# A change to a kernel

A Trainium2 kernel in raw Bass. Each change is traced through the code before it is run; then its result is given, and at the end why.

## The inputs

From the reference program:

~~~python
D_MODEL = 1024
BATCH = 1
SEQ = 256
DEPTH = 2
N_MEM = 256
HEAD_DIM = 64
MIX_WIDTH = D_MODEL
MEM_HEADS = 4
MEM_WIDTH = MEM_HEADS * HEAD_DIM
MAIN_WIDTH = MIX_WIDTH - MEM_WIDTH
SB_HEADS = MAIN_WIDTH // HEAD_DIM
CONV_WIDTH = 3
D_FF = -(-8 * D_MODEL // (3 * 256)) * 256
N_A_LAYERS = DEPTH // 2
N_B_LAYERS = DEPTH - N_A_LAYERS
BLOCK_Q = 128
EPS = 1e-6
CHUNK = 64
N_META = 16
Q_BLOCK = 128
N_MIXERS = 3
NEG_INF = -1e30
REL_BUCKETS = 32
REL_MAX_DIST = 128
REL_HEADS = 16
D_FF_2 = 2816
A_HEADS = 8
A_HD = 64
A_VD = 2 * A_HD
B_HEADS = 16
B_Q_RANK = 256
B_KV_RANK = 256
B_VD = 64
IDX_HEADS = 8
IDX_DIM = 64
TOPK_MAX = 256
C_Q_HEADS = 16
C_KV_HEADS = 2
C_GROUP = C_Q_HEADS // C_KV_HEADS
C_HD = 64
WINDOW = 128
WINDOW_CHUNKS = -(-WINDOW // CHUNK)
C_BEHIND = WINDOW_CHUNKS * CHUNK
_drawn_inputs = setup_inputs
def setup_inputs(seed=0):
    out = dict(first_inputs(seed))
    for name, value in second_inputs(seed + 1).items():
        if name != "x":
            out[name + "_2"] = value
    return out
def setup_inputs(seed=0):
    import zlib
    import numpy as np
    out = dict(_drawn_inputs(seed))
    spreads = {}
    factors = {'kv_norm': 2.742, 'mem_norm': 5.979, 'b_q_norm_2': 8.0}
    for name, (base, spread) in spreads.items():
        noise = np.random.default_rng([zlib.crc32(name.encode()), seed]).standard_normal(out[name].shape)
        drawn = base * np.exp(spread * noise) if base else spread * noise
        out[name] = __import__('jax').numpy.asarray(drawn.astype(out[name].dtype))
    for name, factor in factors.items():
        out[name] = (out[name] * factor).astype(out[name].dtype)
    return out
~~~

## The kernel

This version passes the check below. Parts that the changes do not touch are left out, as marked.

~~~python
from contextlib import ExitStack
import numpy as np
import concourse.bass as bass
from concourse import mybir
F32 = mybir.dt.float32
F32R = mybir.dt.float32r
ACT = mybir.ActivationFunctionType
ALU = mybir.AluOpType
AX = mybir.AxisListType
P = 128
D = 1024
KT = D // P
SEQ = 256
META = 16
TOK = META + SEQ
REAL = slice(META, TOK)
ALL = slice(0, TOK)
F = 2816
# ... lines 19 to 22 left out
MEM = 256
# ... lines 24 to 28 left out
SLOT = 3 * KT * P
# ... lines 30 to 32 left out
COL_A, COL_B, COL_M = slice(0, KEYS_A), slice(KEYS_A, KEYS_A + TOK), slice(KEYS_A + TOK, KEYS_A + TOK + META)
LOG = KEYS_A + TOK + META
LOGB = KEYS_A + TOK
KEY_TILES = (slice(0, META), QA, QB)
# ... lines 37 to 47 left out
        self.name, self.count, self.dmas, self.size, self.first = name, count, dmas, size, None
class Chunks:
    def __init__(self, stages):
        self.stages, self.at, self.landed = stages, [], []
        total = [0, 0]
        for st in stages:
# ... lines 54 to 60 stand in the diff
    triple = KT * P * 3
    names = [("mem0", 2, 3, triple), ("conv", MT, 3, triple), ("wo0", 4, 2, 2 * KT * P),
             ("up0", FT, 2, 2 * KT * P), ("down0", KT, 1, F),
             ("mem1", 2, 3, triple), ("stick", MT, 3, triple), ("wo1", 4, 2, 2 * KT * P),
# ... lines 65 to 73 left out
def two_blocks(nc, A, out):
    st, chunks = plan()
    ctx = ExitStack()
    def sb(name, shape, dt=F32, where=ctx):
        return where.enter_context(nc.sbuf_tensor(name, shape, dt))
    def sem(name):
        return ctx.enter_context(nc.semaphore(name))
    with ctx:
# ... lines 82 to 84 left out
        raw = [sb(f"raw{s}", [P, SLOT]) for s in range(2)]
        w_hi = [sb(f"w_hi{s}", [P, SLOT], F32R) for s in range(2)]
        w_lo = [sb(f"w_lo{s}", [P, SLOT], F32R) for s in range(2)]
        rstd, lnv, ssq, sq = sb("rstd", [P, TOK]), sb("lnv", [P, TOK]), sb("ssq", [P, TOK]), sb("sq", [P, 2, TOK])
        ident, ones, halves, tri = (sb(n, [P, P]) for n in ("ident", "ones", "halves", "tri"))
        eps, gains, small = sb("eps", [P, 1]), sb("gains", [P, P + KT]), sb("small", [P, 4])
# ... lines 91 to 93 left out
        with ExitStack() as one:
# ... lines 95 to 100 left out
            with ExitStack() as ph:
                xin, memin = sb("xin", [P, 2, D], F32, ph), sb("memin", [P, 2, D], F32, ph)
                metain = sb("metain", [META, D], F32, ph)
                vecs, vecs2 = sb("vecs", [P, P], F32, ph), sb("vecs2", [4, P], F32, ph)
            with ExitStack() as ph:
                qkv = sb("qkv", [P, 2, 3, SEQ], F32, ph)
                cu, cy = sb("cu", [P, 2, SEQ + 2], F32, ph), sb("cy", [P, 2, SEQ], F32, ph)
                vn, pm, ptm = sb("vn", [P, 2, P], F32, ph), sb("pm", [P, 4, MEM], F32, ph), sb("ptm", [P, 2, 2 * SEQ], F32, ph)
# ... lines 109 to 115 stand in the diff
            act2_hi, act2_lo = sb("act2_hi", [P, FT, TOK], F32R, ph), sb("act2_lo", [P, FT, TOK], F32R, ph)
            gate2, up2 = sb("gate2", [P, 2, TOK], F32, ph), sb("up2", [P, 2, TOK], F32, ph)
        with ExitStack() as ph:
            aqkv = sb("aqkv", [P, 2, 3, TOK], F32, ph)
# ... lines 120 to 147 left out
        bank = ctx.enter_context(nc.psum_tensor("bank", [P, 8, 512], F32))
        scratch = nc.dram_tensor("bias_rows", [HEADS, SPAN], F32, kind="Internal").ap()
        skewed = nc.dram_tensor("bias_copies", [P, HEADS, SPAN], F32, kind="Internal").ap()
        landed = [sem(f"landed{s}") for s in range(2)]
        head_ready, rest_ready = sem("head_ready"), sem("rest_ready")
# ... lines 153 to 158 stand in the diff
        mem_in = [sem(f"mem_in{half}") for half in range(2)]
        rb_in, rows_built, rows_stored, rows_copied = (sem(n) for n in ("rb_in", "rows_built", "rows_stored", "rows_copied"))
        uv_in, bias_cleared, bias_in, bias_ready = sem("uv_in"), sem("bias_cleared"), sem("bias_in"), sem("bias_ready")
        ident_ready, consts, causal_ready = sem("ident_ready"), sem("consts"), sem("causal_ready")
        vecs_turned, gains_ready, meta_turned = sem("vecs_turned"), sem("gains_ready"), sem("meta_turned")
        turned, meta_hi, input_ready = sem("turned"), sem("meta_hi"), sem("input_ready")
        lam_dots, lam_exp = sem("lam_dots"), sem("lam_exp")
        sq_ready, ssq_ready, xg_hi_ready, xg_ready = sem("sq_ready"), sem("ssq_ready"), sem("xg_hi_ready"), sem("xg_ready")
        stats_done, ln_done, rstd_ready = sem("stats_done"), sem("ln_done"), sem("rstd_ready")
        gate_ready, silu_ready = sem("gate_ready"), sem("silu_ready")
        act_full, act_hi_ready, act_ready = sem("act_full"), sem("act_hi_ready"), sem("act_ready")
        y_full, y_hi_ready, y_ready = sem("y_full"), sem("y_hi_ready"), sem("y_ready")
        v_turned, v_ready, o_done = sem("v_turned"), sem("v_ready"), sem("o_done")
        m_scores, m_max, m_exp, m_probs = sem("m_scores"), sem("m_max"), sem("m_exp"), sem("m_probs")
        m_turned, m_pt = sem("m_turned"), sem("m_pt")
        s_scores, s_masked, s_log, s_soft = sem("s_scores"), sem("s_masked"), sem("s_log"), sem("s_soft")
        s_tails, s_loga, s_probs = sem("s_tails"), sem("s_loga"), sem("s_probs")
        a_sq, a_sums, a_rms, a_qk, a_vt, a_v = (sem(n) for n in ("a_sq", "a_sums", "a_rms", "a_qk", "a_vt", "a_v"))
        a_logits, a_max, a_exp, a_pd, a_turned, a_pt = (sem(n) for n in ("a_logits", "a_max", "a_exp", "a_pd", "a_turned", "a_pt"))
        a_o, a_osq, a_osum, a_orms, a_oy = (sem(n) for n in ("a_o", "a_osq", "a_osum", "a_orms", "a_oy"))
        i_cqs, i_cq_sum, i_rcq, i_cq, i_cq_hi, i_cq_ready = (sem(n) for n in ("i_cqs", "i_cq_sum", "i_rcq", "i_cq", "i_cq_hi", "i_cq_ready"))
# ... lines 180 to 187 left out
        prep_cols = [slice(0, MEM)] + [REAL] * 5 + [ALL] * 5 + [REAL]
# ... lines 189 to 195 left out
        def width(c):
            return c.stop - c.start
# ... lines 198 to 212 left out
        def mem_exps(q):
            return bank[:, 4 + q // 2, (q % 2) * MEM:(q % 2 + 1) * MEM]
        soft_tail = bank[:, 4:6, 0:384]
# ... lines 216 to 222 stand in the diff
                self.prep = feeds - 1
                self.hi, self.lo, self.gate, self.up, self.act_cols = hi, lo, gate, up, act_cols
                self.ups, self.downs = st[f"up{n}"], st[f"down{n}"]
# ... lines 226 to 255 left out
        def _(sp):
            def tiles(w, lo=0, hi=None):
                w = w if hi is None else w[:, lo:hi]
                return w.rearrange("(k p) (j n) -> p k j n", p=P, n=P)
            def pick(v, j):
                return v[:, :, j, :] if isinstance(j, int) else v[:, :, bass.ds(j, 1), :].rearrange("p k a n -> p k (a n)")
            def part(s, q, n=KT * P):
                return raw[s][:, q * n:(q + 1) * n].rearrange("p (k n) -> p k n", n=P)
            def free(stage, c):
                g = stage.first + c
                if not isinstance(g, int) or g >= 2:
                    sp.wait_ge(rest_ready, g - 1)
            def load(stage, c, s, *sources):
                slot = (stage.first + s) % 2
                free(stage, c)
                for q, src in enumerate(sources):
# ... lines 272 to 280 stand in the diff
                    load(outs[n][0], c, c % 2, pick(v, 2 * c), pick(v, 2 * c + 1))
            def feed_forward(f, gate, up, down, beside=None):
                for first, last, also in ((0, 8, beside), (8, FT // 2, None)):
# ... lines 284 to 289 left out
                with sp.Fori(0, KT // 2) as i:
                    for s in range(2):
                        slot = (f.downs.first + s) % 2
                        free(f.downs, 2 * i + s)
                        sp.dma_start(raw[slot][:, 0:F].rearrange("p (k n) -> p k n", n=P),
                                     pick(v, 2 * i + s)).then_inc(landed[slot], 16)
            def x_input():
                sp.dma_start(xin[:, :, :], A["x"][0].rearrange("(t p) n -> p t n", p=P)).then_inc(x_in, 16)
            def other_vectors():
                for w, r in ((A["ffn_norm"], G_FFN), (A["final_norm"], G_FINAL), (A["ln_ffn1_2"], G_FFN1), (A["ln_mix_2"], G_LNMIX),
                             (A["ln_ffn2_2"], G_FFN2), (A["conv_w"][0], G_CONV), (A["b_latent_norm_2"][0], G_LATENT), (A["b_q_norm_2"][0], G_BQ)):
                    src = rows_of(w)
# ... lines 302 to 367 left out
        def _(gp):
            steps = [0]
            def settle(ins):
                steps[0] += 1
                ins.then_inc(g_step, 1)
                gp.wait_ge(g_step, steps[0])
            def split(g, a, b):
                slot, t = g % 2, slice(a, b)
                gp.wait_ge(head_ready, g + 1)
                return gp.tensor_tensor(w_lo[slot][:, t], raw[slot][:, t], w_hi[slot][:, t].bitcast(F32), ALU.subtract)
# ... lines 378 to 386 left out
            settle(gp.memset(halves[0:HD, 0:HD], 1.0))
            settle(gp.memset(halves[HD:P, HD:P], 1.0))
            settle(gp.memset(vis[0:HD, META + HD:KEYS_A], NEG))
# ... lines 390 to 404 stand in the diff
                    with gp.Fori(0, KT // 2) as i:
                        for s in range(2):
                            sum_squares(e, 2 * i + s, s)
            def input_sums():
                clear_ssq(5)
# ... lines 410 to 427 stand in the diff
            gp.dma_start(rbT[:, :], A["rel_bias_2"].rearrange("b h -> h b"), allow_slow_non_contiguous=True).then_inc(rb_in, 16)
            gp.wait_ge(rb_in, 16)
            for a, b, bucket in BUCKETS:
# ... lines 431 to 434 left out
            def feed_forward(f):
                with gp.Fori(0, FT // 2) as i:
                    for s in range(2):
# ... lines 438 to 443 left out
                        gp.tensor_tensor(tile(f.lo, c, f.act_cols), up, tile(f.hi, c, f.act_cols).bitcast(F32),
                                         ALU.subtract).then_inc(act_ready, 1)
# ... lines 446 to 521 left out
        def _(act):
            steps = [0]
            def settle(ins):
                steps[0] += 1
                ins.then_inc(a_step, 1)
                act.wait_ge(a_step, steps[0])
            def tables(name):
                act.preload_act_table_set(name)
            def split(stage, pair, s):
                g, slot = stage.first + 2 * pair + s, (stage.first + s) % 2
                act.wait_ge(landed[slot], landed_at(stage, pair, s))
                if not isinstance(g, int) or g >= 2:
                    act.wait_ge(weights_used, g - 1)
                act.activation(w_hi[slot][:, 0:stage.size], raw[slot][:, 0:stage.size], ACT.Copy).then_inc(head_ready, 1)
            def split_ahead(g):
# ... lines 537 to 549 stand in the diff
                    if t == len(prep_targets[e]) - 1:
                        ins.then_inc(xg_hi_ready, 1)
            def prepare(e, d, s, src):
                square(e, d, s, src)
                gained(e, d, src)
            def inverse_rms(e):
                c = prep_cols[e]
                act.wait_ge(stats_done, e + 1)
                act.activation(lnv[:, c], stats_bank(e), ACT.Ln, bias=eps[:, 0:1], scale=1.0 / D).then_inc(ln_done, 1)
                act.wait_ge(ln_done, e + 1)
                act.activation(rstd_m[:, c] if e == 0 else rstd[:, c], lnv[:, c], ACT.Exp, scale=-0.5).then_inc(rstd_ready, 1)
            def y_head(n, d, c, src):
                act.activation(y_hi[:, d, c], src, ACT.Copy).then_inc(y_hi_ready, 1)
            def tile_ahead(stage):
                g, (_, pair, s) = stage.first + 2, place(stage.first + 2)
                act.wait_ge(landed[g % 2], landed_at(stage, pair, s))
                act.wait_ge(weights_used, g - 3)
                act.activation(w_hi[g % 2][:, AHEAD], raw[g % 2][:, 0:KT * P], ACT.Copy).then_inc(tile_head, 1)
            for w, r in ((A["mix_norm"], G_MIX), (A["kv_norm"], G_KV), (A["mem_norm"], G_MEM)):
# ... lines 569 to 592 stand in the diff
            def mem_chain(u):
                act.wait_ge(m_max, u + 1)
                for q in range(4):
                    exps = mem_exps(q)
# ... lines 597 to 600 left out
                act.activation(ptm[:, :, :], bank[:, 6:8, :], ACT.Copy).then_inc(m_pt, 1)
            def split_first_tile(g):
                act.wait_ge(landed[g % 2], chunks.landed[g])
                act.wait_ge(weights_used, g - 1)
                act.activation(w_hi[g % 2][:, 0:KT * P], raw[g % 2][:, 0:KT * P], ACT.Copy).then_inc(stick_head, 1)
            def split_others(g):
                t = slice(KT * P, place(g)[0].size)
                act.activation(w_hi[g % 2][:, t], raw[g % 2][:, t], ACT.Copy).then_inc(head_ready, 1)
            def stick_chain(u):
# ... lines 610 to 612 left out
                act.activation(soft_tail, sl[:, :, :], ACT.Ln, bias=ones[:, 0:1]).then_inc(s_log, 1)
# ... lines 614 to 617 left out
            def pair_end(n, d):
                act.wait_ge(o_done, n + 1)
                act.activation(y_hi[:, d, REAL], bank[:, 3, 0:SEQ], ACT.Copy).then_inc(y_hi_ready, 1)
            def first_mixers(layer):
                m = st[f"mem{layer}"]
                for c in range(2 + MT):
                    if layer and c >= 2:
                        split_first_tile(m.first + c + 2)
# ... lines 626 to 632 stand in the diff
                        pair_end(attends("mem", 2 * layer + c), 6 + c)
                    elif layer:
                        stick_chain(c - 2)
                        if c == MT + 1:
                            tile_ahead(st["wo1"])
                        pair_end(attends("stick", c - 2), c - 2)
                    else:
                        act.wait_ge(y_full, c - 1)
                        act.activation(y_hi[:, c - 2, REAL], cy[:, c % 2, :], ACT.Copy).then_inc(y_hi_ready, 1)
                if not layer:
                    tile_ahead(st["wo0"])
            def diff_mixer():
                first = st["diff"].first
                def head_of_output(b):
                    act.wait_ge(a_oy, b + 1)
                    act.activation(y_hi[:, b, :], oy[:, :], ACT.Copy).then_inc(y_hi_ready, 1)
# ... lines 649 to 717 left out
            def values(n):
                act.wait_ge(i_vb, n + 1)
                k, half = width(KEY_TILES[n // 2]), n % 2
# ... lines 721 to 761 left out
            def second_tile(stage):
                g, t = stage.first + 2, slice(KT * P, 2 * KT * P)
                act.wait_ge(weights_used, g - 1)
                act.activation(w_hi[g % 2][:, t], raw[g % 2][:, t], ACT.Copy).then_inc(head_ready, 1)
            def out_projection(n):
                stage, e, c, _ = outs[n]
                for i in range(4):
# ... lines 769 to 774 left out
                    for d in (2 * i, 2 * i + 1):
                        if i < 3:
                            prepare(e, d, d % 2, x[:, d, c])
                        else:
                            gained(e, d, x[:, d, c])
# ... lines 780 to 786 stand in the diff
            def input_rms():
                act.wait_ge(stats_done, 6)
                act.activation(lnv[:, REAL], stats_bank(5), ACT.Ln, bias=eps[:, 0:1], scale=1.0 / D).then_inc(ln_done, 1)
                act.wait_ge(ln_done, 6)
                act.activation(final_rstd[:, REAL], lnv[:, REAL], ACT.Exp, scale=-0.5).then_inc(rstd_ready, 1)
                act.wait_ge(input_ready, 1)
                act.activation(lnv[:, :], input_ssq, ACT.Ln, bias=eps[:, 0:1], scale=1.0 / D).then_inc(ln_done, 1)
                act.wait_ge(ln_done, 7)
                act.activation(rstd[:, :], lnv[:, :], ACT.Exp, scale=-0.5).then_inc(rstd_ready, 1)
            def feed_forward(f):
# ... lines 797 to 803 left out
                def split_halves():
                    slot, n = downs.first % 2, F // 2
                    act.wait_ge(landed[slot], landed_at(downs, 0, 0))
# ... lines 807 to 867 left out
        def _(v):
            steps = [0]
            def settle(ins):
                steps[0] += 1
                ins.then_inc(v_step, 1)
                v.wait_ge(v_step, steps[0])
            def split(stage, pair, s):
                g, slot, n = stage.first + 2 * pair + s, (stage.first + s) % 2, stage.size
                v.wait_ge(head_ready, g + 1)
                v.tensor_tensor(w_lo[slot][:, 0:n], raw[slot][:, 0:n], w_hi[slot][:, 0:n].bitcast(F32), ALU.subtract).then_inc(rest_ready, 1)
# ... lines 878 to 880 left out
            def prepare(e, d, s, src):
                if prep_targets[e]:
                    v.wait_ge(xg_hi_ready, xg_first[e] + (d // 2 * 2 + 2 if e < 2 else d + 1))
                for t, (hi, lo, gain, cols) in enumerate(prep_targets[e]):
                    ins = v.scalar_tensor_tensor(out=tile(lo, d, cols), in0=src, scalar=column(gains, gain + d),
                                                 in1=tile(hi, d, cols).bitcast(F32), op0=ALU.mult, op1=ALU.subtract)
                    if t == len(prep_targets[e]) - 1:
                        ins.then_inc(xg_ready, 1)
            def tile_ahead(n):
                slot = (outs[n][0].first + 2) % 2
                v.wait_ge(tile_head, (3, 4, 6, 7)[n])
                v.tensor_tensor(w_lo[slot][:, AHEAD], raw[slot][:, 0:KT * P], w_hi[slot][:, AHEAD].bitcast(F32),
                                ALU.subtract).then_inc(tile_rest, 1)
            def first_tile_of(g):
                t = slice(0, KT * P)
                v.wait_ge(head_ready, g + 1)
                v.tensor_tensor(w_lo[g % 2][:, t], raw[g % 2][:, t], w_hi[g % 2][:, t].bitcast(F32), ALU.subtract).then_inc(tile_rest, 1)
# ... lines 898 to 928 stand in the diff
            def lambda_ends():
                v.wait_ge(lam_exp, 1)
                settle(v.tensor_tensor(lam[:, :], edots[:, 0:1], edots[:, 1:2], ALU.subtract))
                settle(v.tensor_scalar(lam[:, :], lam[:, :], 0.8 - 0.6, -1.0, ALU.add, ALU.mult))
# ... lines 933 to 942 left out
            def mem_chain(u, take, split_next):
                v.wait_ge(m_scores, u + 1)
                v.tensor_reduce(nm1[:, :], bank[:, 4:6, :].rearrange("p e (t m) -> p (e t) m", m=MEM), AX.X, ALU.max, negate=True).then_inc(m_max, 1)
# ... lines 946 to 980 left out
            def first_mixers(layer, e):
                m, main = st[f"mem{layer}"], st["stick" if layer else "conv"]
                y0 = KT * layer
                v.wait_ge(rstd_ready, e + 1 if layer else 1)
                if not layer:
                    v.memset(cu[:, :, 0:2], 0.0)
                def take_part(u, p):
                    if u < 2:
                        factor, scale = (rstd_m[:, :], None) if p < 2 else (rstd[:, REAL], HD ** -0.5)
                        take(m, u, p, qkv[:, u % 2, (1, 2, 0)[p], :], bank[:, p, 0:SEQ], factor, scale)
                    elif u < 2 + MT:
                        take(main, u - 2, p, qkv[:, u % 2, p, :], bank[:, p, 0:SEQ], rstd[:, REAL])
# ... lines 993 to 1001 stand in the diff
                    def split_next():
                        if c + 2 not in SHARED[layer]:
                            if c + 1 in SHARED[layer] or not layer and c == 0:
                                v.wait_ge(rest_ready, m.first + c + 2)
# ... lines 1006 to 1013 stand in the diff
                        if c == MT + 1:
                            tile_ahead(1)
                        pair_end(y0 + c, c - 2)
                    else:
# ... lines 1018 to 1023 left out
                        v.tensor_tensor(y_lo[:, c - 2, REAL], cy[:, c % 2, :], y_hi[:, c - 2, REAL].bitcast(F32), ALU.subtract).then_inc(y_ready, 1)
# ... lines 1025 to 1027 left out
            def diff_mixer():
                stage = st["diff"]
                tiles = tuple(enumerate((COL_A, COL_B, COL_M)))
                v.wait_ge(rstd_ready, 8)
# ... lines 1032 to 1085 left out
            def index():
# ... lines 1087 to 1119 left out
                tiles = tuple(enumerate((COL_A, COL_B)))
# ... lines 1121 to 1140 left out
            def pick_mixer():
                index()
                first = st["uq"].first
                tiles = [(t, col, e) for t, col in enumerate((COL_A, COL_B)) for e in range(2)]
                for i in range(2, 11):
# ... lines 1146 to 1170 left out
                    if b >= 0:
                        v.wait_ge(y_hi_ready, 3 * KT + b + 1)
                        v.tensor_tensor(y_lo[:, b, REAL], bank[:, 2, HD:HD + SEQ], y_hi[:, b, REAL].bitcast(F32),
                                        ALU.subtract).then_inc(y_ready, 1)
# ... lines 1175 to 1177 left out
            def second_tile(n):
                g, t = outs[n][0].first + 2, slice(KT * P, 2 * KT * P)
                v.wait_ge(head_ready, g + 1)
                v.wait_ge(rest_ready, g)
                v.tensor_tensor(w_lo[g % 2][:, t], raw[g % 2][:, t], w_hi[g % 2][:, t].bitcast(F32), ALU.subtract).then_inc(rest_ready, 1)
            def out_projection(n):
                stage, e, c, _ = outs[n]
                for i in range(4):
# ... lines 1186 to 1189 left out
                        second_tile(n)
                    elif i < 3:
                        split_ahead(stage.first + i)
# ... lines 1193 to 1199 stand in the diff
                v.wait_ge(stats_done, 7)
                v.wait_ge(rstd_ready, 6)
                settle(v.tensor_tensor(input_ssq, stats_bank(6), final_rstd, ALU.mult))
                v.tensor_tensor(input_ssq, input_ssq, final_rstd, ALU.mult).then_inc(input_ready, 1)
                first_tile_of(st["up2"].first + 2)
            def feed_forward(f, before_last=None):
# ... lines 1206 to 1209 left out
                v.wait_ge(rstd_ready, f.prep + 1)
# ... lines 1211 to 1214 left out
                def split_halves():
                    slot, half = downs.first % 2, F // 2
# ... lines 1217 to 1261 left out
                down(KT - 2, 0, lambda: split_ahead(downs.first + KT - 2))
                if before_last:
                    before_last()
# ... lines 1265 to 1270 stand in the diff
            first_mixers(1, 3)
            out_projection(1)
            feed_forward(ffns[1])
# ... lines 1274 to 1286 left out
        def _(pe):
            mm = pe.matmul
            def product(to, slot, at, moving, cols, order=range(KT), before=None, start=True, stop=True):
                hi, lo = moving
                for i, k in enumerate(order):
                    if before:
                        before(i, k)
                    w = slice(at + k * P, at + (k + 1) * P)
                    mm(to, lhsT=w_hi[slot][:, w], rhs=hi[:, k, cols], start=start and i == 0, stop=False)
# ... lines 1296 to 1311 stand in the diff
                mm(stats_bank(6)[:, REAL], lhsT=ones[:, :], rhs=gated_ssq, start=True, stop=True).then_inc(stats_done, 1)
            def turn(to, src, rows=P):
                return pe.transpose(out=to, in_=src, identity=ident[0:rows, 0:rows])
            pe.wait_ge(ident_ready, 1)
            for _ in range(12):
# ... lines 1317 to 1340 stand in the diff
                for d in range(KT):
                    ins = turn(bank[:, 5, d * META:(d + 1) * META], metain[:, d * P:(d + 1) * P], META)
                ins.then_inc(meta_turned, 1)
            def half(e):
# ... lines 1345 to 1400 left out
                    ins.then_inc(o_done, 1)
                return [scores, lambda: turn_values(g, q), tails, outputs]
            def mixer_part(stage, u, p, moving, cols, before=None, tiles=range(KT)):
# ... lines 1404 to 1409 stand in the diff
                    if g:
                        pe.wait_ge(drained, g)
                elif n not in (0, 8, 16):
                    pe.wait_ge(parts_read, 2 * n - 1 + p)
                ins = product(bank[:, p, 0:width(cols)], g % 2, p * KT * P, moving, cols, tiles, before, 0 in tiles, KT - 1 in tiles)
                if KT - 1 in tiles:
                    ins.then_inc(parts if p < 2 else weights_used, 1)
            def first_mixers(layer, e):
                m, main = st[f"mem{layer}"], st["stick" if layer else "conv"]
                mems, own, shared = ((mg_hi, mg_lo), slice(0, MEM)), (xg, REAL), ((kv_hi, kv_lo), slice(0, SEQ))
                steps = [None] * 4
                for u in range(3 + MT):
                    g, n = m.first + u, KT * layer + u
                    for p in range(3):
# ... lines 1424 to 1443 stand in the diff
                            early(layer, 3)
                    if u < 2:
                        steps = mem_steps(2 * layer + u, g, u % 2, mixer_order(m, u), n)
                    else:
                        steps = stick_steps(u - 2, g, u % 2, mixer_order(main, u - 2), n) if layer and u < 2 + MT else [None] * 4
            def diff_steps(h):
                q = h % 2
                def sums():
# ... lines 1452 to 1493 left out
            def diff_mixer():
                stage, steps = st["diff"], [diff_steps(h) for h in range(8)]
                for i in range(8):
                    def part(p, tiles=range(KT)):
                        mixer_part(stage, i, p, xg, ALL, operand(7) if i == 0 and p == 0 else None, tiles)
                        if i == 0 and p == 0:
                            stats(7)
                    sums, turn_values, logits, _, _, _ = steps[i - 1] if i else [None] * 6
# ... lines 1502 to 1506 left out
                sums, turn_values, logits, turn_probs, outputs, out_sums = steps[7]
# ... lines 1508 to 1600 left out
            def pick_steps(c):
                def logits():
# ... lines 1603 to 1609 left out
                    for e in range(2):
                        for t, col in enumerate((COL_A, COL_B)):
                            for r in range(2):
                                ins = mm(bank[:, 3 + e, col], lhsT=queries(c)[:, 2 * e + r, t * P:(t + 1) * P], rhs=kk[:, r, 0:width(col)],
                                         start=r == 0, stop=r == 1)
                                if e == late:
# ... lines 1616 to 1619 left out
                                    sums = mm(bank[:, 5, 384 + n:385 + n], lhsT=qs[:, n // 2 * 2, n % 2 * P:(n % 2 + 1) * P], rhs=ones[:, 0:1],
# ... lines 1621 to 1797 left out
~~~

## The check

Each version is built for the chip and then run in the instruction-level simulator with its race detector on. The run must end, and the outputs must be finite and agree with the reference within bounds. A version can fail by a data race, a semaphore race, a deadlock, NaN or inf, wrong values, a read of memory that it has not written, or a refusal by the build. The simulator fills memory that was never written with NaN and refuses most reads of bytes that still belong to an earlier tile.

## Change 1, to the kernel above

~~~diff
--- before.py
+++ after.py
@@ -54,7 +54,7 @@
             st.first = len(self.at)
             for i in range(st.count):
                 g = len(self.at)
-                total[g % 2] += 16 * st.dmas
+                total[g % 2] += 16 * st.dmas if g else 0
                 self.at.append((st, i))
                 self.landed.append(total[g % 2])
 def plan():
@@ -109,7 +109,9 @@
                 nm1, sm1, rs1 = (sb(n, [P, 4], F32, ph) for n in ("nm1", "sm1", "rs1"))
                 zm, sl, spl = (sb(n, [P, 2, 384], F32, ph) for n in ("zm", "sl", "spl"))
                 causal = sb("causal", [P, 384], F32, ph)
-                first_sq = sb("first_sq", [P, KT, SEQ], F32, ph)
+                row_sq = sb("row_sq", [P, 2, D], F32, ph)
+                row_sums, row_sum = sb("row_sums", [P, 2, 2], F32, ph), sb("row_sum", [P, 2], F32, ph)
+                diag = sb("diag", [P, 2, 2, P], F32, ph)
                 rbT, brow = sb("rbT", [HEADS, 32], F32, ph), sb("brow", [HEADS, SPAN], F32, ph)
         bias = sb("bias", [P, HEADS, LOG])
         with ExitStack() as ph:
@@ -153,6 +155,10 @@
         half_head, half_rest = sem("half_head"), sem("half_rest")
         tile_head, tile_rest = sem("tile_head"), sem("tile_rest")
         stick_head = sem("stick_head")
+        first_in = [sem(f"first_in{q}") for q in range(3)]
+        second_head, second_rest = sem("second_head"), sem("second_rest")
+        rows_summed, diag_ready = sem("rows_summed"), sem("diag_ready")
+        x_copied, others_read = sem("x_copied"), sem("others_read")
         weights_used, drained = sem("weights_used"), sem("drained")
         parts, parts_read = sem("parts"), sem("parts_read")
         x_in, meta_in, vec_first, vec_in = (sem(n) for n in ("x_in", "meta_in", "vec_first", "vec_in"))
@@ -216,7 +222,11 @@
         def input_tile(n):
             return bank[:, n // 2, (n % 2) * SEQ:(n % 2 + 1) * SEQ]
         def stats_bank(e):
-            return bank[:, {0: 3, 6: 6}.get(e, 7), 0:width(prep_cols[e])]
+            if e == 0:
+                return bank[:, 7, MEM:2 * MEM]
+            return bank[:, {1: 3, 6: 6}.get(e, 7), 0:width(prep_cols[e])]
+        def summed(e):
+            return KT * (e - 2)
         class FeedForward:
             def __init__(self, n, cols, feeds, scale, hi, lo, gate, up, act_cols):
                 self.n, self.cols, self.feeds, self.scale = n, cols, feeds, scale
@@ -272,9 +282,13 @@
                     sp.dma_start(part(slot, q), src).then_inc(landed[slot], 16)
             def mixer(stage, *columns):
                 for c in range(stage.count):
-                    load(stage, c, c % 2, *(pick(v, j + c) for v, j in columns))
-                    if stage is st["mem0"]:
-                        (x_input if c == 0 else other_vectors)()
+                    if c or stage is not st["mem0"]:
+                        load(stage, c, c % 2, *(pick(v, j + c) for v, j in columns))
+                        continue
+                    for q, (v, j) in enumerate(columns):
+                        sp.dma_start(part(0, q), pick(v, j)).then_inc(first_in[q], 16)
+                        if q < 2:
+                            (x_input, other_vectors)[q]()
             def out_projection(n, w):
                 v = tiles(w)
                 for c in range(4):
@@ -390,15 +404,14 @@
             settle(gp.memset(vis[0:HD, KEYS_A + TOK - HD:LOGB], NEG))
             gp.sem_inc(consts, 1)
             def clear_ssq(e):
-                if e:
-                    gp.wait_ge(stats_done, e)
+                gp.wait_ge(stats_done, e)
                 settle(gp.memset(ssq[:, :], 0.0))
-            def sum_squares(e, d, s, squares=None):
-                n, c = KT * e + d, prep_cols[e]
+            def sum_squares(e, d, s):
+                n, c = summed(e) + d, prep_cols[e]
                 gp.wait_ge(sq_ready, n + 1)
                 if not isinstance(n, int) or n >= 1:
                     gp.wait_ge(ssq_ready, n)
-                gp.tensor_tensor(ssq[:, c], ssq[:, c], sq[:, s, c] if squares is None else squares, ALU.add).then_inc(ssq_ready, 1)
+                gp.tensor_tensor(ssq[:, c], ssq[:, c], sq[:, s, c], ALU.add).then_inc(ssq_ready, 1)
             def sums(e):
                 if e < PREPS:
                     clear_ssq(e)
@@ -410,18 +423,14 @@
                 settle(gp.memset(gated_ssq, 0.0))
                 with gp.Fori(0, KT // 2) as i:
                     for s in range(2):
-                        n = 5 * KT + 2 * (2 * i + s)
+                        n = summed(5) + 2 * (2 * i + s)
                         gp.wait_ge(sq_ready, n + 1)
                         gp.wait_ge(ssq_ready, n)
                         gp.tensor_tensor(ssq[:, REAL], ssq[:, REAL], sq[:, s, REAL], ALU.add).then_inc(ssq_ready, 1)
                         gp.wait_ge(sq_ready, n + 2)
                         gp.tensor_tensor(gated_ssq, gated_ssq, gated_sq[:, s, :], ALU.add).then_inc(ssq_ready, 1)
-            for e in range(2):
-                clear_ssq(e)
-                for d in range(KT):
-                    sum_squares(e, d, d % 2, first_sq[:, d, :])
             n = KT * P
-            gp.wait_ge(rest_ready, 1)
+            split(0, 2 * n, 3 * n).then_inc(rest_ready, 1)
             split(1, n, 2 * n)
             gp.wait_ge(tile_rest, first_tiles(st["mem0"], 1))
             split(1, 2 * n, 3 * n).then_inc(rest_ready, 1)
@@ -537,13 +546,10 @@
                 if g + 2 < len(chunks.at):
                     split(*place(g + 2))
             def square(e, d, s, src):
-                n = KT * e + d
-                if e >= 2:
+                n = summed(e) + d
+                if not isinstance(n, int) or n >= 2:
                     act.wait_ge(ssq_ready, n - 1)
-                elif e == 1:
-                    act.wait_ge(ssq_ready, d + 1)
-                squares = sq[:, s, prep_cols[e]] if e >= 2 else first_sq[:, d, :]
-                act.activation(squares, src, ACT.Square).then_inc(sq_ready, 1)
+                act.activation(sq[:, s, prep_cols[e]], src, ACT.Square).then_inc(sq_ready, 1)
             def gained(e, d, src):
                 for t, (hi, _, gain, c) in enumerate(prep_targets[e]):
                     ins = act.activation(tile(hi, d, c), src, ACT.Copy, scale=column(gains, gain + d))
@@ -569,24 +575,41 @@
                 src = rows_of(w)
                 act.dma_start(vecs[r:r + src.shape[0], :], src).then_inc(vec_first, 16)
             tables("natural_log_exp_and_others")
+            def first_tile_head(q, signal):
+                t = slice(q * KT * P, (q + 1) * KT * P)
+                act.wait_ge(first_in[q], 16)
+                act.activation(w_hi[0][:, t], raw[0][:, t], ACT.Copy).then_inc(signal, 1)
+            for half in range(2):
+                c = slice(half * (D // 2), (half + 1) * (D // 2))
+                act.wait_ge(mem_in[half], 16)
+                for t in range(2):
+                    act.activation(row_sq[:, t, c], memin[:, t, c], ACT.Square, accum_out=row_sums[:, half, t:t + 1]).then_inc(rows_summed, 1)
             act.wait_ge(gains_ready, 1)
             act.wait_ge(consts, 1)
-            def split_first(g):
-                act.wait_ge(landed[g], chunks.landed[g])
-                for a, b, signal in ((0, 1, tile_head), (1, 3, head_ready)):
-                    t = slice(a * KT * P, b * KT * P)
-                    act.activation(w_hi[g][:, t], raw[g][:, t], ACT.Copy).then_inc(signal, 1)
             for d in range(KT):
                 act.wait_ge(turned, d // 2 + 1)
-                prepare(0, d, d % 2, input_tile(d))
-            split_first(0)
+                gained(0, d, input_tile(d))
+                if d == KT // 2 - 1:
+                    first_tile_head(0, tile_head)
+            inverse_rms(0)
+            first_tile_head(1, second_head)
+            act.wait_ge(x_in, 16)
+            act.wait_ge(rows_summed, 4)
+            for t in range(2):
+                act.activation(row_sq[:, t, :], xin[:, t, :], ACT.Square, accum_out=row_sum[:, t:t + 1]).then_inc(rows_summed, 1)
             for d in range(KT):
                 act.wait_ge(turned, (KT + d) // 2 + 1)
-                prepare(1, d, d % 2, input_tile(KT + d))
-                if d == KT // 2:
-                    inverse_rms(0)
-            split_first(1)
+                gained(1, d, input_tile(KT + d))
+            first_tile_head(2, head_ready)
+            for d in (0, 1, 6, 7):
+                act.wait_ge(xg_ready, KT + d // 2 * 2 + 2)
+                ins = act.activation(x[:, d, REAL], input_tile(KT + d), ACT.Copy)
+            ins.then_inc(x_copied, 1)
             inverse_rms(1)
+            act.wait_ge(landed[1], chunks.landed[1])
+            for a, b, signal in ((0, 1, tile_head), (1, 3, head_ready)):
+                t = slice(a * KT * P, b * KT * P)
+                act.activation(w_hi[1][:, t], raw[1][:, t], ACT.Copy).then_inc(signal, 1)
             def values_turned(n):
                 act.wait_ge(v_turned, n + 1)
                 act.activation(vn[:, :, :], bank[:, 6, 0:2 * P].rearrange("p (a b) -> p a b", b=P), ACT.Copy).then_inc(v_ready, 1)
@@ -626,7 +649,7 @@
                     else:
                         split_ahead(m.first + c)
                     if c < 2:
-                        if not layer and c == 0:
+                        if not layer and c == 1:
                             act.wait_ge(lam_dots, 1)
                             act.activation(edots[:, :], dots[:, :], ACT.Exp).then_inc(lam_exp, 1)
                         mem_chain(2 * layer + c)
@@ -780,7 +803,7 @@
                 split_ahead(stage.first + 3)
             def prepare_input(d, s):
                 src = tile(x, d, REAL)
-                act.wait_ge(ssq_ready, 5 * KT + 2 * d - 2)
+                act.wait_ge(ssq_ready, summed(5) + 2 * d - 2)
                 act.activation(sq[:, s, REAL], src, ACT.Square).then_inc(sq_ready, 1)
                 act.activation(gated_sq[:, s, :], src, ACT.Square, scale=column(gains, G_FINAL + d)).then_inc(sq_ready, 1)
                 act.activation(tile(xg_hi, d, REAL), src, ACT.Copy, scale=column(gains, G_REBASE + d)).then_inc(xg_hi_ready, 1)
@@ -898,31 +921,46 @@
             v.wait_ge(vecs_turned, 1)
             v.tensor_copy(gains[:, 0:G_FIRST], bank[:, 7, 0:G_FIRST]).then_inc(gains_ready, 1)
             v.wait_ge(gains_ready, 1)
-            for d in range(KT):
-                prepare(0, d, d % 2, input_tile(d))
             first_tile = slice(0, KT * P)
             def split_first_tile(g):
                 v.wait_ge(tile_head, g + 1)
                 v.tensor_tensor(w_lo[g][:, first_tile], raw[g][:, first_tile], w_hi[g][:, first_tile].bitcast(F32),
                                 ALU.subtract).then_inc(tile_rest, 1)
+            def spread(e, sums):
+                for t in range(2):
+                    ins = v.tensor_scalar(diag[:, e, t, :], ident[:, :], sums[:, t:t + 1], None, ALU.mult)
+                ins.then_inc(diag_ready, 1)
+            v.wait_ge(rows_summed, 4)
+            settle(v.tensor_tensor(row_sums[:, 0, :], row_sums[:, 0, :], row_sums[:, 1, :], ALU.add))
+            spread(0, row_sums[:, 0, :])
+            for d in range(KT // 2):
+                prepare(0, d, d % 2, input_tile(d))
             split_first_tile(0)
-            v.wait_ge(head_ready, 1)
-            others = slice(KT * P, 3 * KT * P)
-            v.tensor_tensor(w_lo[0][:, others], raw[0][:, others], w_hi[0][:, others].bitcast(F32), ALU.subtract).then_inc(rest_ready, 1)
+            for d in range(KT // 2, KT):
+                prepare(0, d, d % 2, input_tile(d))
+            second_tile_of = slice(KT * P, 2 * KT * P)
+            v.wait_ge(second_head, 1)
+            v.tensor_tensor(w_lo[0][:, second_tile_of], raw[0][:, second_tile_of], w_hi[0][:, second_tile_of].bitcast(F32),
+                            ALU.subtract).then_inc(second_rest, 1)
+            v.wait_ge(rows_summed, 6)
+            spread(1, row_sum)
             for d in range(KT):
-                v.wait_ge(xg_hi_ready, KT + d // 2 * 2 + 2)
-                v.tensor_copy(x[:, d, REAL], input_tile(KT + d))
                 prepare(1, d, d % 2, input_tile(KT + d))
-            split_first_tile(1)
-            def other_inputs():
+            def copy_x():
+                for d in range(2, 6):
+                    ins = v.tensor_copy(x[:, d, REAL], input_tile(KT + d))
+                ins.then_inc(x_copied, 1)
+            def copy_others():
                 v.wait_ge(vecs_turned, 2)
                 v.tensor_copy(gains[:, G_FIRST:P], bank[:, 6, G_FIRST:P])
-                settle(v.tensor_copy(small[:, 0:3], bank[:, 6, P:P + 3]))
+                v.tensor_copy(small[:, 0:3], bank[:, 6, P:P + 3])
+                v.wait_ge(meta_turned, 1)
+                settle(v.tensor_copy(x[:, :, 0:META], bank[:, 5, 0:KT * META].rearrange("p (d m) -> p d m", m=META)))
+                v.sem_inc(others_read, 1)
+            def other_inputs():
                 v.tensor_scalar(small[:, 0:1], small[:, 0:1], 0.8, None, ALU.mult)
                 v.tensor_tensor(gains[:, G_REBASE:G_REBASE + KT], gains[:, G_FINAL:G_FINAL + KT], gains[:, G_FFN1:G_FFN1 + KT], ALU.mult)
                 v.tensor_scalar(small[:, 1:2], small[:, 1:2], HD ** -0.5, None, ALU.mult).then_inc(gains_ready, 1)
-                v.wait_ge(meta_turned, 1)
-                v.tensor_copy(x[:, :, 0:META], bank[:, 5, 0:KT * META].rearrange("p (d m) -> p d m", m=META))
                 v.tensor_tensor(lprod[:, 0, :], lamb[:, 0, :], lamb[:, 1, :], ALU.mult)
                 settle(v.tensor_tensor(lprod[:, 1, :], lamb[:, 2, :], lamb[:, 3, :], ALU.mult))
                 v.tensor_reduce(dots[:, :], lprod[:, :, :], AX.X, ALU.add).then_inc(lam_dots, 1)
@@ -993,9 +1031,12 @@
                 take_part(0, 0)
                 take_part(0, 1)
                 if not layer:
-                    other_inputs()
+                    copy_x()
                 v.wait_ge(rstd_ready, e + 1)
                 take_part(0, 2)
+                if not layer:
+                    copy_others()
+                    split_first_tile(1)
                 for c in range(2 + MT):
                     def next_part(p):
                         take_part(c + 1, p)
@@ -1006,8 +1047,8 @@
                             split_ahead(m.first + c)
                     if c < 2:
                         mem_chain(2 * layer + c, next_part, split_next)
-                        if not layer and c == 0:
-                            lambda_ends()
+                        if not layer:
+                            (other_inputs if c == 0 else lambda_ends)()
                         pair_end(y0 + c, 6 + c)
                     elif layer:
                         stick_chain(c - 2, next_part)
@@ -1193,7 +1234,7 @@
                     for d in ((), range(4), (4, 5), (6, 7))[i]:
                         prepare(e, d, d % 2, x[:, d, c])
                 for d in (6, 7):
-                    v.wait_ge(ssq_ready, KT * e + d - 1)
+                    v.wait_ge(ssq_ready, summed(e) + d - 1)
                     v.tensor_tensor(sq[:, d % 2, c], x[:, d, c], x[:, d, c], ALU.mult).then_inc(sq_ready, 1)
                 split_ahead(stage.first + 3)
             def input_rms():
@@ -1265,6 +1306,7 @@
                 down(KT - 1, 1)
                 split_ahead(downs.first + KT - 1)
             first_mixers(0, 1)
+            v.wait_ge(x_copied, 2)
             out_projection(0)
             v.wait_ge(rows_stored, 16)
             feed_forward(ffns[0])
@@ -1296,16 +1338,17 @@
                     mm(to, lhsT=w_hi[slot][:, w], rhs=lo[:, k, cols], start=False, stop=False)
                     ins = mm(to, lhsT=w_lo[slot][:, w], rhs=hi[:, k, cols], start=False, stop=stop and i == len(order) - 1)
                 return ins
+            def memory_operand(i, k):
+                pe.wait_ge(xg_ready, max(k + 1, 2))
             def operand(e):
                 return lambda i, k: pe.wait_ge(xg_ready, xg_first[e] + k + 1)
             def stats(e):
                 c = prep_cols[e]
-                pe.wait_ge(ssq_ready, KT * (e + 1))
-                if e:
-                    pe.wait_ge(rstd_ready, e)
+                pe.wait_ge(ssq_ready, summed(e + 1))
+                pe.wait_ge(rstd_ready, e)
                 mm(stats_bank(e), lhsT=ones[:, :], rhs=ssq[:, c], start=True, stop=True).then_inc(stats_done, 1)
             def input_stats():
-                pe.wait_ge(ssq_ready, 7 * KT)
+                pe.wait_ge(ssq_ready, summed(7))
                 pe.wait_ge(rstd_ready, 5)
                 mm(stats_bank(5), lhsT=ones[:, :], rhs=ssq[:, REAL], start=True, stop=True).then_inc(stats_done, 1)
                 mm(stats_bank(6)[:, 0:META], lhsT=ones[:, :], rhs=meta_ssq, start=True, stop=True)
@@ -1317,24 +1360,31 @@
                 turn(bank[:, 6, 0:P], ident[:, :])
             pe.wait_ge(vec_first, 48)
             turn(bank[:, 7, 0:G_FIRST], vecs[0:G_FIRST, :], G_FIRST).then_inc(vecs_turned, 1)
-            for n in range(2 * KT):
-                d, src = n % KT, (memin, xin)[n // KT]
-                if n < KT and d % (KT // 2) == 0:
-                    pe.wait_ge(mem_in[d // (KT // 2)], 16)
-                if n == KT:
-                    pe.wait_ge(x_in, 16)
-                if n == 2 * KT - 2:
-                    pe.wait_ge(gains_ready, 1)
+            def turn_inputs(n, src):
                 for t in range(2):
-                    ins = turn(input_tile(n)[:, t * P:(t + 1) * P], src[:, t, d * P:(d + 1) * P])
+                    ins = turn(input_tile(n)[:, t * P:(t + 1) * P], src[:, t, n % KT * P:(n % KT + 1) * P])
                 if n % 2:
                     ins.then_inc(turned, 1)
+            for n in range(KT):
+                if n % (KT // 2) == 0:
+                    pe.wait_ge(mem_in[n // (KT // 2)], 16)
+                turn_inputs(n, memin)
+            def row_stats(e):
+                pe.wait_ge(diag_ready, e + 1)
+                for t in range(2):
+                    ins = mm(stats_bank(e)[:, t * P:(t + 1) * P], lhsT=ones[:, :], rhs=diag[:, e, t, :], start=True, stop=True)
+                ins.then_inc(stats_done, 1)
             pe.wait_ge(consts, 1)
-            pe.wait_ge(xg_ready, KT)
-            stats(0)
+            row_stats(0)
+            def x_turned():
+                pe.wait_ge(x_in, 16)
+                pe.wait_ge(rstd_ready, 1)
+                for n in range(KT, 2 * KT):
+                    turn_inputs(n, xin)
+                row_stats(1)
             def other_inputs():
                 pe.wait_ge(vec_in, 16 * 14)
-                pe.wait_ge(xg_ready, 2 * KT)
+                pe.wait_ge(x_copied, 2)
                 turn(bank[:, 6, 0:P], vecs[:, :])
                 turn(bank[:, 6, P:P + 3], vecs2[0:3, :], 3).then_inc(vecs_turned, 1)
                 pe.wait_ge(meta_in, 16)
@@ -1404,6 +1454,8 @@
                 g, n = stage.first + u, mixer_order(stage, u)
                 if p == 0 and (stage.name == "mem0" or stage.name == "diff" and u >= 2):
                     pe.wait_ge(tile_rest, first_tiles(stage, u))
+                elif g == 0:
+                    pe.wait_ge(second_rest if p == 1 else rest_ready, 1)
                 elif p < 2:
                     pe.wait_ge(rest_ready, g + 1)
                 if p == 2:
@@ -1424,20 +1476,23 @@
                         if steps[0] and p == 0 and u != 1:
                             steps[0]()
                         if u == 1 and p == 0:
-                            tiles = 3 if layer else 6
+                            tiles = 3 if layer else 4
                             mixer_part(m, u, p, *mems, tiles=range(tiles))
+                            if not layer:
+                                pe.wait_ge(others_read, 1)
                             steps[0]()
                             mixer_part(m, u, p, *mems, tiles=range(tiles, KT))
                         elif u < 2:
-                            mixer_part(m, u, p, *(mems if p < 2 else own), before=operand(e) if u == 0 and p == 2 else None)
+                            before = operand(e) if p == 2 else memory_operand if p == 0 and not layer else None
+                            mixer_part(m, u, p, *(mems if p < 2 else own), before=before if u == 0 else None)
                         elif u < 2 + MT:
                             mixer_part(main, u - 2, p, *(shared if p and layer else own))
                         else:
                             early(layer, p, range(EARLY if layer or p == 2 else EARLY + 1))
-                        if u == 0 and p == (0 if layer else 2):
+                        if u == 0 and layer and p == 0:
                             stats(e)
-                            if not layer:
-                                other_inputs()
+                        if u == 0 and not layer and p in (0, 2):
+                            (other_inputs if p else x_turned)()
                         if steps[p + 1]:
                             steps[p + 1]()
                         if u == 2 + MT and layer and p == 2:
~~~

### Trace

1. The hunks, in order.
- `Chunks`: chunk 0 adds 0 to slot 0's `landed` total.
- Buffers: `first_sq` is replaced by `row_sq`, `row_sums`, `row_sum`, `diag`. New semaphores are `first_in`, `second_head`, `second_rest`, `rows_summed`, `diag_ready`, `x_copied`, `others_read`.
- `stats_bank`: e=0 moves to bank 7 columns 256:512, e=1 to bank 3. `summed(e)` = 8(e-2).
- SP: chunk 0 signals `first_in[q]` per tile.
- GpSimd: the sums for e=0,1 go. It now splits tile 2 of chunk 0 and raises `rest_ready`.
- ACT: row squares with accumulators, tile-by-tile heads for chunk 0, half of the x copy, chunk 1 head later, lambda exp at c=1.
- Vector: `spread`, split of tiles 0 and 1 of chunk 0, `copy_x`, `copy_others`, later `split_first_tile(1)`.
- PE: `row_stats`, `x_turned` after the first product, new waits for g==0, tiles 4 instead of 6.

2. Counts. Chunk 0 has `landed` 0, so chunk 2 is the first 48 on `landed[0]`, which matches the DMAs that now increment it. `ssq_ready` starts at e=2: n=0..7, then 8.., and `input_stats` waits for summed(7)=40 = 24+16. `square` skips its wait for n=0,1 and at n=2 waits for 1, which frees `sq` slot 0. The counts agree.

3. Does old storage clash with the new buffers? One `ph` holds xin 0-8192, memin to 16384, metain to 20480, vecs to 20992, vecs2 to 21504, by allocation order. In the next one qkv, cu, cy, vn, pm, ptm end at 19488, nm1/sm1/rs1 at 19568, zm/sl/spl at 28800, causal at 30336. `row_sq` starts past 21504, so ACT may write it while memin is live. `v.memset(cu[:, :, 0:2], 0.0)` hits bytes of xin. Vector has by then passed `rows_summed` 6 (ACT's reads of xin) and `xg_hi_ready` for e=1, behind all eight `turned` counts (PE's reads). metain under ptm and zm is read before `meta_turned`, and `others_read` holds the first score step. Growth is about 2 KiB; the total cannot be formed.

4. PSUM. `row_stats(0)` writes bank 7, where Vector copied the gains. `diag_ready` 1 comes after Vector's own `gains_ready` wait, so that read is over. PE then writes x tiles into bank 7 only after `rstd_ready` 1, when ACT has read the statistic. The first product writes bank 0 after `memory_operand` waits for at least 2, so both memory tiles there are consumed. Bank 3 for e=1 held tiles 6 and 7, consumed at `xg_ready` 8.

5. The x copies. Vector takes d=2..5 in banks 5 and 6. ACT takes 0,1 (bank 4) and 6,7 (bank 7). ACT waits for 8+2=10 and 8+8=16 on `xg_ready`, so Vector is out of each bank. PE overwrites banks 6 and 5 after `x_copied` 2. No collision remains.

6. Could the start-up deadlock? ACT sums memin without Vector. Vector spreads, PE gives `stats_done` 1, ACT gives tile 0 at d=3, then `rstd_ready` 1 and `second_head`. PE does product p=0, turns x, and `row_stats(1)` needs `diag_ready` 2, which needs `rows_summed` 6 from ACT before ACT needs `turned` 5. PE at u=1 needs `tile_rest` 2, which follows `copy_others`, whose `vecs_turned` 2 and `meta_turned` PE issued after u=0 p=2. Lambda: Vector raises `lam_dots` after `mem_chain` 0, and ACT waits for it at c=1. No cycle appears.

7. Chunk 0's raw slot. Its release was formerly Vector's `rest_ready` increment on the split of tiles 1 and 2, after its split of tile 0. Now three reads for `w_lo[0]` exist: Vector on tile 0 (`tile_rest`), Vector on tile 1 (`second_rest`), GpSimd on tile 2 (`split(0, 2 * n, 3 * n).then_inc(rest_ready, 1)`). SP's `free` for chunk 2 is `sp.wait_ge(rest_ready, g - 1)`, i.e. 1, before DMAs into all three parts of `raw[0]`. Does `rest_ready` 1 imply Vector's two reads are done?

8. Follow it back. GpSimd's split waits only for `head_ready` 1. ACT raises that in `first_tile_head(2, head_ready)`, after `gained(1, d)` with `turned` up to 8. PE's x turns follow the p=0 product, which waited for `tile_rest` 1 and `xg_ready` 8. So tile 0's read is ordered before the load.

9. Tile 1: Vector's `v.tensor_tensor(w_lo[0][:, second_tile_of], raw[0][:, second_tile_of], ...)` comes after `prepare(0, 7)`, the last Vector instruction this chain observes. Its completion goes to `second_rest`, awaited by PE only at p=1, after `x_turned` has already signalled every `turned`. ACT's `rows_summed` work does not wait for Vector's tile 1 split, and its `xg_ready` waits beyond 8 come after `first_tile_head(2, ...)`. GpSimd has no wait on `second_rest`. Chunk 1, by contrast, keeps `gp.wait_ge(tile_rest, first_tiles(st["mem0"], 1))` before its release. So on the printed lines the chunk 2 DMA into columns 1024:2048 of `raw[0]` is unordered with Vector's read of them. The engines have independent instruction streams tied only by semaphores, as the Trainium skill's architecture overview states, so likely timing is no order.

10. Could `w_hi[0]` or `w_lo[0]` suffer too? ACT rewrites `w_hi[0]` for g=2 after `weights_used` 1, which PE gives after waiting for `second_rest` and `rest_ready`. These are closed. SP's order between `mem0` and the `conv` loads is left out; an unseen wait there cannot be assumed.

11. Weighing: counts, banks, aliasing and start-up order hold. One fault was found: the release of `raw[0]` to chunk 2 no longer covers Vector's tile 1 split. In practice the DMA probably starts later, so the values would be right, but an order-based detector should report the write against the read. The forecast is a data race on `raw0`; the doubt lies in the unprinted SP lines.

Verdict before the run: it fails with a data race (chance of passing: 30 in 100).

### Result

The version failed with a data race.

~~~text
RaceCondition: Single-core race (core 0)
WRITE(raw0) without proper synchronization with prior op READ(raw0) which is DVE instruction #14, but this WRITE is only synchronized with DVE instructions through #13. The current op is SDMA packets on HWDGE queue of SP (qSPDynamicHW) engines 0,1,2,3,4,5,6,7,8,9,10,11,12,13,14,15 (#25 on engine 0).
Prior Instruction I-3601 : DVE TensorTensor wait:S[second_head]>=1 out=[dt.float32r@w_lo0_set+1024:[[3072, 128], [1, 1024]]] in=[dt.float32@raw0_set+1024:[[3072, 128], [1, 1024]], dt.float32@w_hi0_set+1024:[[3072, 128], [1, 1024]]] op=AluOpType.subtract  update:S[second_rest]++1
Current Instruction I-78 :  SP DMACopy out=[dt.float32@raw0_set+1024:[[3072, 128], [128, 8], [1, 128]]] in=[dt.float32@in_a_in_set+768:[[2560, 128], [327680, 8], [1, 128]]] queue=qSPDynamicHW mode=Copy oob_is_err=True cce_op=AluOpType.bypass single_packet=False ant_dge_precooked=True  update:S[landed0]+=16
~~~

## Trying a fix

Step 9 found it. DVE instruction #14 is the tile 1 split that increments `second_rest`; the SP write to `raw0` is ordered only through #13, because `rest_ready` 1 now comes from GpSimd alone. The release must also cover `second_rest`; waiting in GpSimd restores the meaning of `rest_ready` for every waiter.

~~~diff
--- before.py
+++ after.py
@@ -431,4 +431,5 @@
                         gp.tensor_tensor(gated_ssq, gated_ssq, gated_sq[:, s, :], ALU.add).then_inc(ssq_ready, 1)
             n = KT * P
+            gp.wait_ge(second_rest, 1)
             split(0, 2 * n, 3 * n).then_inc(rest_ready, 1)
             split(1, n, 2 * n)
~~~

The increment that releases `raw[0]` now follows `second_rest` 1, hence #14 and Vector's earlier tile 0 split. No count changes. Vector's split needs `second_head` and the memory tiles, none of which waits for `rest_ready`, so no cycle arises. Chunk 1 already has its `tile_rest` wait. The remaining risk is a second fault that stopped the run too late to show, in the moved `x` copies, the new buffers over old ones, or the left-out lines. Chance of passing: 79 in 100.

The patched version passed the check.

The patched version passed in the simulator and was not run on a chip. The patch cures the fault: the added wait orders the reload after Vector's read. It gives up the overlap of GpSimd's tile 2 split with Vector's tile 1 split. SP's `free` for chunk 2 could instead wait for `second_rest` 1 before the load and keep that overlap.

## Why change 1 failed

The deciding rule is in the message: a write must be synchronized with the earlier read. Before the change, Vector split tiles 1 and 2 in one instruction that itself raised `rest_ready`, so the same SP wait covered the read. The Trainium skill's architecture overview calls unsynchronized concurrent access a real hazard. A chip could therefore subtract from overwritten weights if Vector were late; not run.

The trace in hindsight. The forecast was right. Step 9 decided it, after step 7 asked whether `rest_ready` 1 covers Vector's reads. Step 11's doubt about the unprinted SP lines is settled: nothing there orders this DMA. Step 6's value 2 and step 8's `tile_rest` 1 rest on the left-out `first_tiles`, but step 8's order for tile 0 holds without it, since `split_first_tile(0)` stands before the last prepares that raise `xg_ready` to 8. Step 11's remark that the values would be right is a guess that no run tests. The failing run stopped at the race, but the patched version, which adds only one GpSimd wait, supports steps 2 to 6 on counts, banks, storage and start-up.

To carry over. When one engine's split of a buffer is divided among engines with separate semaphores, check that the wait before the next write into that buffer covers every reader, directly or through a chain of waits, not only the one that inherited the old signal.
